# Scratch placement for summing repeated experts' gates across heads, split between the retrieval phase and the expert sweeps

A Trainium2 kernel in raw Bass, reviewed for correctness before it was run.

## The reference

~~~python
import jax
import jax.numpy as jnp
from jax import lax
import numpy as np
D_MODEL = 1024
BATCH = 1
SEQ = 1024
DEPTH = 1
MIX_WIDTH = D_MODEL
GLA_WIDTH = MIX_WIDTH // 2
POOL_WIDTH = MIX_WIDTH - GLA_WIDTH
GLA_HEADS = 4
GLA_DV = GLA_WIDTH // GLA_HEADS
GLA_DK = GLA_DV // 2
GLA_KEY_WIDTH = GLA_HEADS * GLA_DK
GLA_GATE_RANK = 16
GLA_TAU = 16.0
GLA_CHUNK = 64
POOL_WINDOWS = (2, 4, 8, 16)
POOL_GROUPS = len(POOL_WINDOWS)
POOL_GROUP_WIDTH = POOL_WIDTH // POOL_GROUPS
PEER_HEADS = 8
PEER_NKEYS = 128
PEER_EXPERTS = PEER_NKEYS * PEER_NKEYS
PEER_QDIM = 256
PEER_HALF = PEER_QDIM // 2
PEER_TOPK = 16
PEER_TOKEN_BLOCK = 128
N_MOD = 6
EPS = 1e-6
IN_SIZES = (GLA_KEY_WIDTH, GLA_KEY_WIDTH, GLA_WIDTH, GLA_WIDTH, GLA_GATE_RANK, GLA_GATE_RANK, POOL_WIDTH)
IN_COLS = sum(IN_SIZES)
IN_SPLITS = tuple(int(s) for s in np.cumsum(IN_SIZES)[:-1])
kernel_name = "hybrid_gla_pool_peer_encoder_layer"
def rmsnorm(x, g):
    xf = x.astype(jnp.float32)
    y = xf * lax.rsqrt(jnp.mean(xf * xf, axis=-1, keepdims=True) + EPS)
    return (y * g.astype(jnp.float32)).astype(x.dtype)
def gla_chunked(q, k, v, log_a, strict):
    B, H, S, dk = q.shape
    dv = v.shape[-1]
    C = GLA_CHUNK
    n = S // C
    qc = q.reshape(B, H, n, C, dk).astype(jnp.float32)
    kc = k.reshape(B, H, n, C, dk).astype(jnp.float32)
    vc = v.reshape(B, H, n, C, dv).astype(jnp.float32)
    b = jnp.cumsum(log_a.reshape(B, H, n, C, dk), axis=3)
    b_last = b[:, :, :, -1:, :]
    q_dec = qc * jnp.exp(b)
    k_inv = kc * jnp.exp(-b)
    k_end = kc * jnp.exp(b_last - b)
    scores = jnp.einsum('bhnid,bhnjd->bhnij', q_dec, k_inv)
    mask = jnp.tril(jnp.ones((C, C), dtype=bool), k=-1 if strict else 0)
    scores = jnp.where(mask, scores, 0.0)
    o_intra = jnp.einsum('bhnij,bhnjv->bhniv', scores, vc)
    u = jnp.einsum('bhnjd,bhnjv->bhndv', k_end, vc)
    gamma = jnp.exp(b_last[:, :, :, 0, :])
    def step(state, inp):
        g_n, u_n = inp
        return g_n[..., None] * state + u_n, state
    init = jnp.zeros((B, H, dk, dv), jnp.float32)
    _, s_prev = lax.scan(step, init, (jnp.moveaxis(gamma, 2, 0), jnp.moveaxis(u, 2, 0)))
    s_prev = jnp.moveaxis(s_prev, 0, 2)
    o_inter = jnp.einsum('bhnid,bhndv->bhniv', q_dec, s_prev)
    return (o_intra + o_inter).reshape(B, H, S, dv)
def gla_group(q, k, v, r, af, ab, w_af, b_af, w_ab, b_ab, g_head):
    B, S, _ = q.shape
    def heads(t, d):
        return t.reshape(B, S, GLA_HEADS, d).transpose(0, 2, 1, 3)
    qh = heads(q, GLA_DK) * (GLA_DK ** -0.5)
    kh = heads(k, GLA_DK)
    vh = heads(v, GLA_DV)
    log_af = jax.nn.log_sigmoid((af @ w_af + b_af).astype(jnp.float32)) / GLA_TAU
    log_ab = jax.nn.log_sigmoid((ab @ w_ab + b_ab).astype(jnp.float32)) / GLA_TAU
    o_f = gla_chunked(qh, kh, vh, heads(log_af, GLA_DK), strict=False)
    o_b = jnp.flip(gla_chunked(jnp.flip(qh, 2), jnp.flip(kh, 2), jnp.flip(vh, 2),
                               jnp.flip(heads(log_ab, GLA_DK), 2), strict=True), 2)
    o = jnp.transpose(o_f + o_b, (0, 2, 1, 3)).astype(q.dtype)
    o = rmsnorm(o, g_head.reshape(GLA_HEADS, GLA_DV)).reshape(B, S, GLA_WIDTH)
    return o * jax.nn.silu(r)
def pool_group(p, w_pool, pool_scale):
    B, S, W = p.shape
    pf = p.astype(jnp.float32)
    cs = jnp.concatenate([jnp.zeros((B, 1, W), jnp.float32), jnp.cumsum(pf, axis=1)], axis=1)
    pos = jnp.arange(S)
    outs = []
    for gi, w in enumerate(POOL_WINDOWS):
        sl = slice(gi * POOL_GROUP_WIDTH, (gi + 1) * POOL_GROUP_WIDTH)
        lo = jnp.clip(pos - w // 2, 0, S)
        hi = jnp.clip(pos + w // 2, 0, S)
        seg = cs[:, :, sl]
        total = seg[:, hi] - seg[:, lo]
        count = (hi - lo).astype(jnp.float32)[None, :, None]
        outs.append(total / count - pf[:, :, sl])
    pooled = jnp.stack(outs, axis=2).astype(p.dtype)
    y = jnp.einsum('bsgc,gcd->bsgd', pooled, w_pool)
    return y.reshape(B, S, POOL_WIDTH) * pool_scale
def peer_ffn(h, w_q, sub_keys, u_tab, v_tab):
    B, S, D = h.shape
    T = B * S
    K = PEER_TOPK
    ht = h.reshape(T, D)
    q = (ht @ w_q).reshape(T, PEER_HEADS, 2, PEER_HALF)
    s = jnp.einsum('thpd,hpnd->thpn', q, sub_keys).astype(jnp.float32)
    vals, idx = lax.top_k(s, K)
    cand = vals[:, :, 0, :, None] + vals[:, :, 1, None, :]
    top_s, top_pos = lax.top_k(cand.reshape(T, PEER_HEADS, K * K), K)
    i1 = jnp.take_along_axis(idx[:, :, 0], top_pos // K, axis=-1)
    i2 = jnp.take_along_axis(idx[:, :, 1], top_pos % K, axis=-1)
    experts = (i1 * PEER_NKEYS + i2).reshape(T, PEER_HEADS * K)
    gates = jax.nn.softmax(top_s, axis=-1).reshape(T, PEER_HEADS * K)
    nb = T // PEER_TOKEN_BLOCK
    def block(args):
        xb, eb, gb = args
        a = jax.nn.gelu(jnp.einsum('td,ted->te', xb, u_tab[eb]), approximate=False)
        coeff = (gb * a.astype(jnp.float32)).astype(xb.dtype)
        return jnp.einsum('te,ted->td', coeff, v_tab[eb])
    y = lax.map(block, (ht.reshape(nb, PEER_TOKEN_BLOCK, D),
                        experts.reshape(nb, PEER_TOKEN_BLOCK, PEER_HEADS * K),
                        gates.reshape(nb, PEER_TOKEN_BLOCK, PEER_HEADS * K)))
    return y.reshape(B, S, D)
def setup_inputs(seed: int = 0) -> dict:
    key = jax.random.key(seed)
    ks = jax.random.split(key, 24)
    L, D = DEPTH, D_MODEL
    f32 = jnp.float32
    def nrm(k, shape, scale):
        return jax.random.normal(k, shape, f32) * scale
    def gain(k, shape):
        return 1.0 + 0.01 * jax.random.normal(k, shape, f32)
    return {
        "x": jax.random.normal(ks[0], (BATCH, SEQ, D), f32),
        "c": jax.random.normal(ks[1], (BATCH, D), f32),
        "w_mod": nrm(ks[2], (L, D, N_MOD * D), 0.5 * D ** -0.5),
        "b_mod": nrm(ks[3], (L, N_MOD * D), 0.01),
        "g_pre_mix": gain(ks[4], (L, D)),
        "g_post_mix": gain(ks[5], (L, D)),
        "w_in": nrm(ks[6], (L, D, IN_COLS), D ** -0.5),
        "w_alpha_f": nrm(ks[7], (L, GLA_GATE_RANK, GLA_KEY_WIDTH), GLA_GATE_RANK ** -0.5),
        "b_alpha_f": nrm(ks[8], (L, GLA_KEY_WIDTH), 0.01),
        "w_alpha_b": nrm(ks[9], (L, GLA_GATE_RANK, GLA_KEY_WIDTH), GLA_GATE_RANK ** -0.5),
        "b_alpha_b": nrm(ks[10], (L, GLA_KEY_WIDTH), 0.01),
        "g_gla_head": gain(ks[11], (L, GLA_WIDTH)),
        "w_pool": nrm(ks[12], (L, POOL_GROUPS, POOL_GROUP_WIDTH, POOL_GROUP_WIDTH), POOL_GROUP_WIDTH ** -0.5),
        "pool_scale": gain(ks[13], (L, POOL_WIDTH)),
        "w_out": nrm(ks[14], (L, MIX_WIDTH, D), MIX_WIDTH ** -0.5),
        "g_pre_ffn": gain(ks[15], (L, D)),
        "g_post_ffn": gain(ks[16], (L, D)),
        "w_peer_q": nrm(ks[17], (L, D, PEER_HEADS * PEER_QDIM), D ** -0.5),
        "peer_sub_keys": nrm(ks[18], (L, PEER_HEADS, 2, PEER_NKEYS, PEER_HALF), PEER_HALF ** -0.5),
        "peer_u": nrm(ks[19], (L, PEER_EXPERTS, D), D ** -0.5),
        "peer_v": nrm(ks[20], (L, PEER_EXPERTS, D), PEER_HEADS ** -0.5),
    }
def reference(x, c, w_mod, b_mod, g_pre_mix, g_post_mix, w_in, w_alpha_f, b_alpha_f, w_alpha_b, b_alpha_b,
              g_gla_head, w_pool, pool_scale, w_out, g_pre_ffn, g_post_ffn, w_peer_q, peer_sub_keys,
              peer_u, peer_v):
    cond = jax.nn.silu(c)
    for l in range(DEPTH):
        mod = cond @ w_mod[l] + b_mod[l]
        sh1, sc1, gt1, sh2, sc2, gt2 = [m[:, None, :] for m in jnp.split(mod, N_MOD, axis=-1)]
        h = rmsnorm(x, g_pre_mix[l]) * (1 + sc1) + sh1
        z = h @ w_in[l]
        q, k, v, r, af, ab, p = jnp.split(z, IN_SPLITS, axis=-1)
        o_gla = gla_group(q, k, v, r, af, ab, w_alpha_f[l], b_alpha_f[l], w_alpha_b[l], b_alpha_b[l],
                          g_gla_head[l])
        o_pool = pool_group(p, w_pool[l], pool_scale[l])
        mix = jnp.concatenate([o_gla.astype(x.dtype), o_pool.astype(x.dtype)], axis=-1) @ w_out[l]
        x = x + gt1 * rmsnorm(mix, g_post_mix[l])
        h2 = rmsnorm(x, g_pre_ffn[l]) * (1 + sc2) + sh2
        y = peer_ffn(h2, w_peer_q[l], peer_sub_keys[l], peer_u[l], peer_v[l])
        x = x + gt2 * rmsnorm(y, g_post_ffn[l])
    return x
_drawn_inputs = setup_inputs
def setup_inputs(seed=0):
    import zlib
    import numpy as np
    out = dict(_drawn_inputs(seed))
    spreads = {}
    factors = {'g_pre_mix': 2.835,
     'g_post_mix': 3.119,
     'b_alpha_f': 7.443,
     'b_alpha_b': 6.528,
     'g_gla_head': 4.303,
     'pool_scale': 3.539,
     'g_post_ffn': 8.0}
    for name, (base, spread) in spreads.items():
        noise = np.random.default_rng([zlib.crc32(name.encode()), seed]).standard_normal(out[name].shape)
        drawn = base * np.exp(spread * noise) if base else spread * noise
        out[name] = jnp.asarray(drawn.astype(out[name].dtype))
    for name, factor in factors.items():
        out[name] = (out[name] * factor).astype(out[name].dtype)
    return out
~~~

## The kernel before

This version read memory that it had not written, or went out of bounds:

~~~text
RuntimeError: Attempt to read data for sbuf tensor cand_rest_3540 (id: 125) accessed memory that's potentially conflicting with
  - repeats_3577 (line 129, 
~~~

Parts that the change does not touch are left out, as marked.

~~~python
from contextlib import ExitStack
import numpy as np
import concourse.bass as bass
from concourse import mybir
F32 = mybir.dt.float32
F32R = mybir.dt.float32r
U32 = mybir.dt.uint32
ALU = mybir.AluOpType
ACT = mybir.ActivationFunctionType
AX = mybir.AxisListType.X
P = 128
D = 1024
S = 1024
KC = D // P
TT = S // P
HALF = 512
N_MOD = 6
EPS = 1e-6
GLA_HEADS, GLA_DK, GLA_DV = 4, 64, 128
PAIRS = GLA_HEADS // 2
CHUNK = 64
NCHUNK = S // CHUNK
TAU = 16.0
RANK = 16
WINDOWS = (2, 4, 8, 16)
PAD = WINDOWS[-1] // 2
HEADS, NKEYS, TOPK = 8, 128, 16
QTILES = 2 * HEADS
LOWEST = -3.0e38
N = NKEYS
CHOSEN = HEADS * TOPK
CAND = TOPK + (TOPK - 1) * TOPK // 2
EARLY = 3
GATHERED = 4
LATE = TT - EARLY
DENSE = TT - GATHERED
GATHERED_TILES = tuple(LATE + s if s < EARLY else DENSE + s - EARLY for s in range(GATHERED))
DTOK = DENSE * P
HEAD_TILES = DENSE - 1
HEAD_GROUP = 2
HEAD_EXPS_AT = (7, 11, 15)
SUMS_IN_RETRIEVAL = {2: (1,), 4: (2,), 5: (3,)}
SUMS_FROM, SUMS_EVERY = 9, 2
LATE_SUMS = [(h, c) for h in range(4, HEADS) for c in range(HEAD_TILES)]
LAST_SUMS_FROM = 47
STAGES = 4
RAWS, SPLITS, GELUS, ACTS, ROWS = 4, 3, 3, 4, 7
TURN = 8
ROUND = 6
TOPK_STAGES = 13
PAIRS_OF_HEADS = HEADS // 2
TOPK_TILES = TT - HEAD_TILES
TOPK_ORDER = tuple(t - HEAD_TILES for t in (HEAD_TILES, *GATHERED_TILES))
HEADS_STAGES = ((0, 1), (2, 3), (4, 5, 6), (7, 8, 9), (10, 11), (12,))
HEADS_LAST = len(HEADS_STAGES)
STEP_STAGES = ((0, 1), (2,), (3,), (4, 5), (6, 7), (8, 9), (10,), (11,), (12,))
PAIR_STEPS = len(STEP_STAGES)
SOFTMAX_AT = PAIRS_OF_HEADS * PAIR_STEPS
TOPK_FROM, TOPK_PERIOD = 7, 40
AG = 2 * DTOK
ZERO_TILES = 16
DENSE_FROM = 2 * N - 8
DENSE_ORDER = (2, 3, 0, 1)
POOL_ADDS = 2
ROWS_FROM, PICKS, BEATS = 133, 4, 4
ROW_EVERY = (5 / 12, 7 / 12)
PICKS_FROM, PICKS_AHEAD = N + 0.75, 12
LEAD = (1.5, 2.5)
VECS = [("b_mod", N_MOD * KC), ("g_pre_mix", KC), ("g_post_mix", KC), ("b_alpha_f", PAIRS),
        ("b_alpha_b", PAIRS), ("g_gla_head", GLA_HEADS), ("pool_scale", 4), ("g_pre_ffn", KC), ("g_post_ffn", KC)]
VCOL = {}
for _name, _n in VECS:
    VCOL[_name] = (sum(n for _, n in VCOL.values()), _n)
NVEC = sum(n for _, n in VECS)
MOD_TILES = N_MOD * KC
MOD_FIRST = 2 * KC
MOD_AT, MOD_GROUP = (3, 4, 5, 7, 8, 10, 11), 5
QKRP = 12
EXP_AT, SCAN_AT, SCANS_BY = (3, 6), (6, 9), 9
QUERY_TILES = (1, 2)
XN_GROUPS = ((0, 1, 2), (3, 4, 5), (6, 7))
def split_hi(act, hi, raw):
    return act.activation(hi, raw, ACT.Copy)
def split_lo(dve, lo, raw, hi):
    return dve.tensor_tensor(lo, raw, hi.bitcast(F32), ALU.subtract)
def tile_product(pe, acc, w_hi, w_lo, a_hi, a_lo, halves=(0, 1), chunks=range(KC)):
    for k in chunks:
        wh, wl = w_hi[:, k * P:(k + 1) * P], w_lo[:, k * P:(k + 1) * P]
        for w, a, first, last in ((wh, a_hi, k == 0, False), (wh, a_lo, False, False), (wl, a_hi, False, k == KC - 1)):
            for half in halves:
                cols = slice(half * HALF, (half + 1) * HALF)
                done = pe.matmul(acc[:, cols], w, a[:, k, cols], start=first, stop=last)
    return done
class Layer:
    def __init__(self, nc, t_in, out):
        self.nc, self.i, self.out = nc, t_in, out
def layer(nc, t_in, out):
    g = Layer(nc, t_in, out)
    with ExitStack() as ctx:
        def sem(name):
            return ctx.enter_context(nc.semaphore(name))
        def small(name, shape, dt=F32):
            return ctx.enter_context(nc.sbuf_tensor(name, shape, dt))
        g.sem = sem
        g.x1_d = nc.dram_tensor("x1_d", (TT, P, D), F32, kind="Internal").ap()
        g.s_d = nc.dram_tensor("s_d", (TOPK_TILES, HEADS // 2, P, 2, 2, NKEYS), F32, kind="Internal").ap()
        g.act_early = nc.dram_tensor("act_early", (NKEYS, P, EARLY * P), F32, kind="Internal").ap()
        if GATHERED > EARLY:
            g.act_last = nc.dram_tensor("act_last", (NKEYS, P, (GATHERED - EARLY) * P), F32, kind="Internal").ap()
        g.act_gates = nc.dram_tensor("act_gates", (NKEYS, P, AG), F32, kind="Internal").ap()
        g.gate_rows_d = nc.dram_tensor("gate_rows_d", (1, 2 * D), F32, kind="Internal").ap()
        g.consts = small("consts", [P, 4 * P])
        g.ident, g.iota = g.consts[:, 0:P], g.consts[:, P:2 * P]
        g.mask_f, g.mask_b = g.consts[:, 2 * P:3 * P], g.consts[:, 3 * P:4 * P]
        g.vecs = small("vecs", [P, NVEC])
        g.vec = lambda name: g.vecs[:, VCOL[name][0]:VCOL[name][0] + VCOL[name][1]]
        g.mod = small("mod", [P, N_MOD * KC])
        g.scale1 = small("scale1", [P, KC])
        g.scale2 = small("scale2", [P, KC])
        g.gate_cols = small("gate_cols", [P, 2 * KC])
        g.gate_rows = small("gate_rows", [P, 2, D])
        g.ssq = small("ssq", [P, 4 * TT])
        g.rstd = small("rstd", [P, 4 * TT])
        g.eps = small("eps", [P, 1])
        g.token_col = small("token_col", [P, GATHERED])
        base = nc.sbuf_base
        base = (base() if callable(base) else base)
        base = (base + 1023) // 1024 * 1024
        g.at = lambda name, kb, shape, dt=F32: nc.alloc_sbuf_tensor_at(name, shape, dt, offset=base + int(kb * 1024))
        g.a_hi = g.at("a_hi", 128, [P, KC, S], F32R)
        g.a_lo = g.at("a_lo", 160, [P, KC, S], F32R)
        projections(g)
        attention(g)
        g.early.close()
        with nc.psum_tensor("mix0", [P, D], F32) as mix0, nc.psum_tensor("mix1", [P, D], F32) as mix1:
            g.mps = [mix0, mix1]
            mix_out(g)
            experts(g)
def mod_column(g, dve, col, w):
    return dve.scalar_tensor_tensor(w, w, 1.0, g.silu_row[:], ALU.mult, ALU.mult, accum_out=g.mod[:, bass.ds(col, 1)])
def modulation(g):
    nc, i = g.nc, g.i
    x = g.at("x", 0, [P, TT, D])
    pairs = [g.at(f"w_mod{s}", kb, [P, 2, D]) for s, kb in enumerate((32, 40, 48, 56, 92, 116))]
    w_mod = [pairs[k % len(pairs)] for k in range(KC)]
    hf = [g.at(f"hf{s}", 104 + 4 * s, [P, S]) for s in range(2)]
    junk = g.at("junk_a", 112, [P, D])
    junk_v = [g.at(f"junk_a{n}", 160 + 4 * n, [P, D]) for n in range(len(XN_GROUPS))]
    shift_scale = g.at("scale_bias", 195.25, [P, KC])
    g.silu_row = g.at("silu_row", 124, [P, D])
    g.early = ExitStack()
    g.early_sems = []
    def sem(name):
        g.early_sems.append(g.early.enter_context(nc.semaphore(name)))
        return g.early_sems[-1]
    consts_in, vecs_in, c_in = sem("consts_in"), sem("vecs_in"), sem("c_in")
    x_in = [sem(f"x_in{t}") for t in range(TT)]
    w_mod_in = [sem(f"w_mod_in{k}") for k in range(KC)]
    silu_ready, eps_ready, ssq_ready, squares_ready, root_ready, rstd_ready, xn_ready = (sem(n) for n in (
        "silu_ready", "eps_ready", "ssq_ready", "squares_ready", "root_ready", "rstd_ready", "xn_ready"))
    cols_ready, turned, hf_ready, a_hi_ready, a_lo_ready = (sem(n) for n in (
        "cols_ready", "turned", "hf_ready", "a_hi_ready", "a_lo_ready"))
    g.w_raw = [g.at(f"w_raw{s}", 68 + 4 * s, [P, D]) for s in range(2)]
    g.w_hi = [g.at(f"w_hi{s}", kb, [P, D], F32R) for s, kb in enumerate((76, 80, 24))]
    g.w_lo = [g.at(f"w_lo{s}", kb, [P, D], F32R) for s, kb in enumerate((84, 88, 28))]
    g.w_raw_in = [g.sem(f"w_raw_in{s}") for s in range(2)]
    g.w_hi_ready, g.w_lo_ready, g.tile_done = g.sem("w_hi_ready"), g.sem("w_lo_ready"), g.sem("z_done")
    g.a_lo_ready, g.cols_ready = a_lo_ready, cols_ready
    g.banks = ExitStack()
    g.acc = [g.banks.enter_context(nc.psum_tensor(f"acc{n}", [P, S], F32)) for n in range(2)]
    tp = [g.banks.enter_context(nc.psum_tensor(f"turn{n}", [P, S], F32)) for n in range(2)]
    g.turn_banks = tp
    def sync(sp):
        def load_columns(k):
            src = i["w_mod"].rearrange("(s n) p d -> n p s d", n=KC)[k, :, 0:2, :]
            sp.dma_start(w_mod[k][:], src).then_inc(w_mod_in[k], 16)
        sp.dma_start(g.silu_row[:], i["c"].to_broadcast([P, D])).then_inc(c_in, 16)
        for t in range(TT):
# ... lines 179 to 302 left out
def projections(g):
# ... lines 304 to 329 left out
    POOL_AT = {1: 0, 3: 1, 4: 2, 6: 3}
# ... lines 331 to 334 left out
    VP = KC * HALF // D
# ... lines 336 to 551 left out
END_ORDER = (1, 0)
def attention(g):
# ... lines 554 to 582 left out
    with ExitStack() as banks:
        bank = lambda name: banks.enter_context(nc.psum_tensor(name, [P, 4, P], F32))
        sps = banks.enter_context(nc.psum_tensor("sps", [P, 2, 2, 4, P], F32))
# ... lines 586 to 761 left out
MIX_ORDER = (4, 5, 6, 7, 0, 1, 2, 3)
WO_SLOTS, WO_AHEAD = 6, 4
def mix_out(g):
# ... lines 765 to 783 left out
    with ExitStack() as banks:
        otp = [banks.enter_context(nc.psum_tensor(f"otp{n}", [P, KC, P], F32)) for n in range(2)]
# ... lines 786 to 944 left out
                tile_product(pe, mps[n], g.wq_hi[n], g.wq_lo[n], g.a_hi, g.a_lo, halves=(0,))
def retrieval_weights(g):
    g.wq_raw = [g.at(f"wq_raw{s}", 116 + 4 * s, [P, D]) for s in range(2)]
    g.wq_hi = [g.at(f"wq_hi{s}", 32 + 4 * s, [P, D], F32R) for s in range(2)]
    g.wq_lo = [g.at(f"wq_lo{s}", 40 + 4 * s, [P, D], F32R) for s in range(2)]
    g.wq_in = [g.sem(f"wq_in{s}") for s in range(2)]
    g.wq_hi_ready, g.wq_lo_ready = g.sem("wq_hi_r"), g.sem("wq_lo_r")
def split_query(g, act, s):
    act.wait_ge(g.wq_in[s], 16)
    split_hi(act, g.wq_hi[s][:], g.wq_raw[s][:]).then_inc(g.wq_hi_ready, 1)
def split_query_lo(g, dve, s):
    dve.wait_ge(g.wq_hi_ready, s + 1)
    split_lo(dve, g.wq_lo[s][:], g.wq_raw[s][:], g.wq_hi[s][:]).then_inc(g.wq_lo_ready, 1)
def topk_buffers(g):
    g.vals = g.at("vals", 102, [P, HEAD_TILES, 2, TOPK])
    g.s_rest = g.at("s_rest", 102.375, [P, HEAD_TILES, 2, NKEYS])
    g.cand = g.at("cand", 105.375, [P, HEAD_TILES, CAND])
    g.tops = g.at("tops", 107, [P, HEAD_TILES, TOPK])
    g.idx = g.at("idx", 107.25, [P, HEAD_TILES, 2, TOPK + 1], U32)
    g.pos = g.at("pos", 107.75, [P, HEAD_TILES, TOPK], U32)
    g.hilo = g.at("hilo", 108, [P, HEAD_TILES, TOPK, 2], U32)
    g.match = g.at("match", 108.5, [P, HEAD_TILES * TOPK * 2, TOPK + 1])
    g.cand_rest = g.at("cand_rest", 108.5, [P, HEAD_TILES, CAND])
def topk_stage(g, dve, stage, scores, tops_out, chosen_out, read_all, done):
    n = len(scores)
    cs = range(n)
    vals, rest, idx, cand, tops, pos, hilo = g.vals, g.s_rest, g.idx, g.cand, g.tops, g.pos, g.hilo
    spare, match = g.cand_rest, g.match[:, 0:n * TOPK * 2]
    dve.drain()
    if stage == 0:
        for c in cs:
            for p in range(2):
                dve.max(vals[:, c, p, 0:8], scores[c][p])
    elif stage == 1:
        for c in cs:
            for p in range(2):
                dve.max_index(idx[:, c, p, 1 - p:9 - p], vals[:, c, p, 0:8], scores[c][p])
                last = dve.match_replace(rest[:, c, p, :], vals[:, c, p, 0:8], scores[c][p], LOWEST)
        last.then_inc(read_all, 1)
    elif stage == 2:
        for c in cs:
            for p in range(2):
                dve.max(vals[:, c, p, 8:16], rest[:, c, p, :])
        dve.tensor_copy(idx[:, 0:n, 0, 0:1], idx[:, 0:n, 0, 1:2])
    elif stage == 3:
        for c in cs:
            for p in range(2):
                dve.max_index(idx[:, c, p, 9 - p:17 - p], vals[:, c, p, 8:16], rest[:, c, p, :])
        dve.tensor_tensor(cand[:, 0:n, 0:TOPK], vals[:, 0:n, 0, 0:1].to_broadcast([P, n, TOPK]), vals[:, 0:n, 1, :], ALU.add)
        later = [P, n, TOPK - 1, TOPK // 2]
        dve.tensor_tensor(cand[:, 0:n, TOPK:].rearrange("p c (a b) -> p c a b", b=TOPK // 2),
                          vals[:, 0:n, 0, 1:].unsqueeze(3).to_broadcast(later),
                          vals[:, 0:n, 1, 0:TOPK // 2].unsqueeze(2).to_broadcast(later), ALU.add)
    elif stage == 4:
        for c in cs:
            dve.max(tops[:, c, 0:8], cand[:, c, :])
    elif stage == 5:
        for c in cs:
            dve.max_index(pos[:, c, 0:8], tops[:, c, 0:8], cand[:, c, :])
            dve.match_replace(spare[:, c, :], tops[:, c, 0:8], cand[:, c, :], LOWEST)
    elif stage == 6:
        for c in cs:
            dve.max(tops[:, c, 8:16], spare[:, c, :])
    elif stage == 7:
        for c in cs:
            dve.max_index(pos[:, c, 8:16], tops[:, c, 8:16], spare[:, c, :])
        dve.tensor_copy(tops_out, tops[:, 0:n, :])
    elif stage == 8:
        dve.tensor_scalar(hilo[:, 0:n, :, 0], pos[:, 0:n, :], 3, None, ALU.logical_shift_right)
        dve.tensor_scalar(hilo[:, 0:n, :, 1], pos[:, 0:n, :], float(TOPK), 8.0, ALU.is_lt, ALU.mult)
    elif stage == 9:
        dve.scalar_tensor_tensor(hilo[:, 0:n, :, 1], hilo[:, 0:n, :, 1], 7, pos[:, 0:n, :], ALU.bitwise_or, ALU.bitwise_and)
    elif stage == 10:
        full = [P, n * TOPK * 2, TOPK + 1]
        dve.tensor_tensor(match, hilo[:, 0:n].rearrange("p c k l -> p (c k l)").unsqueeze(2).to_broadcast(full),
                          g.iota[:, 0:TOPK + 1].unsqueeze(1).to_broadcast(full), ALU.is_equal)
    elif stage == 11:
        full = [P, n, TOPK, 2 * (TOPK + 1)]
        each = match.rearrange("p (c k l) i -> p c k (l i)", k=TOPK, l=2)
        dve.tensor_tensor(each, each, idx[:, 0:n].rearrange("p c l i -> p c (l i)").unsqueeze(2).to_broadcast(full), ALU.mult)
    else:
        dve.tensor_reduce(chosen_out, match, AX, ALU.add).then_inc(done, 1)
def head_stage(g, dve, h, stage):
    scores = [[g.stage[(2 * h + p) % STAGES][:, c, :] for p in range(2)] for c in range(HEAD_TILES)]
    topk_stage(g, dve, stage, scores, g.tops_r[:, :, h, :], g.chosen_r[:, h].rearrange("p c k l -> p (c k l)"),
               g.heads_read, g.heads_done)
def pair_stage(g, dve, x, pair, stage):
    work = g.s_work[(x * PAIRS_OF_HEADS + pair) % 2]
    scores = [[work[:, c, p, :] for p in range(2)] for c in range(2)]
    heads = slice(2 * pair, 2 * pair + 2)
    topk_stage(g, dve, stage, scores, g.tops_a[:, x % 2, heads, :],
               g.chosen_a[:, x % 2, heads].rearrange("p h k l -> p (h k l)"), g.pairs_read, g.pairs_done)
def shift_topk(g, dve, gates, tops, n):
    dve.drain()
    dve.tensor_tensor(gates, tops, tops[:, :, 0:1].to_broadcast([P, n, TOPK]), ALU.subtract).then_inc(g.shifted, 1)
def group_heads(b):
    return slice(HEAD_GROUP * b, HEAD_GROUP * (b + 1))
def shift_heads(g, dve, b):
    tops, gates = g.tops_r[:, :, group_heads(b), :], g.gates_d[:, 0:HEAD_TILES, group_heads(b), :]
    dve.drain()
    dve.tensor_tensor(gates, tops, tops[:, :, :, 0:1].to_broadcast([P, HEAD_TILES, HEAD_GROUP, TOPK]), ALU.subtract)\
       .then_inc(g.heads_shifted, 1)
def exp_heads(g, act, b):
    gates = g.gates_d[:, 0:HEAD_TILES, group_heads(b), :]
    act.wait_ge(g.heads_shifted, b + 1)
    act.activation(gates, gates, ACT.Exp).then_inc(g.heads_exps, 1)
def finish_heads(g, dve, b):
    gates = g.gates_d[:, 0:HEAD_TILES, group_heads(b), :]
    norm = g.norm[:, 0:HEAD_TILES * HEAD_GROUP].rearrange("p (c h) -> p c h", h=HEAD_GROUP)
    dve.wait_ge(g.heads_exps, b + 1)
    dve.tensor_reduce(norm, gates, AX, ALU.add)
    for h in range(HEAD_GROUP * b, HEAD_GROUP * (b + 1)):
        dve.scalar_tensor_tensor(g.sidx[:, 0:HEAD_TILES, h, :], g.chosen_r[:, h, :, :, 1], float(NKEYS), g.chosen_r[:, h, :, :, 0],
                                 ALU.mult, ALU.add)
    dve.drain()
    dve.reciprocal(norm, norm)
    for c in range(HEAD_TILES):
        slots = g.sidx[:, c, group_heads(b), :]
        dve.tensor_scalar(slots, slots, float(AG), g.gate_col[:, c:c + 1], ALU.mult, ALU.add)
    dve.drain()
    dve.tensor_tensor(gates, gates, norm.unsqueeze(3).to_broadcast([P, HEAD_TILES, HEAD_GROUP, TOPK]), ALU.mult)\
       .then_inc(g.scatter_ready, 1)
def norm_topk(g, dve, gates, n, turn):
    norm = g.norm[:, 0:n]
    dve.wait_ge(g.exps, turn + 1)
    dve.tensor_reduce(norm, gates, AX, ALU.add)
    dve.drain()
    dve.reciprocal(norm, norm)
    dve.drain()
    return dve.tensor_tensor(gates, gates, norm.unsqueeze(2).to_broadcast([P, n, TOPK]), ALU.mult)
def gate_sums(g, t, h):
    return (g.sums_head[:, t, h - 1, :] if t < HEAD_TILES else g.sums_last[:, h - 1, :]) if h else g.gates_d[:, t, 0, :]
def sum_repeats(g, dve, t, h):
    before = h * TOPK
    full = [P, TOPK, before]
    same = g.repeats[:, 0:TOPK * before].rearrange("p (a b) -> p a b", b=before)
    earlier = lambda a: a[:, t, 0:h, :].rearrange("p h k -> p (h k)").unsqueeze(1).to_broadcast(full)
    dve.drain()
    dve.tensor_tensor(same, g.sidx[:, t, h, :].unsqueeze(2).to_broadcast(full), earlier(g.sidx), ALU.is_equal)
    dve.drain()
    dve.tensor_tensor(same, same, earlier(g.gates_d), ALU.mult)
    dve.drain()
    dve.tensor_reduce(g.repeated[:], same, AX, ALU.add)
    dve.drain()
    dve.tensor_tensor(gate_sums(g, t, h), g.repeated[:], g.gates_d[:, t, h, :], ALU.add).then_inc(g.summed, 1)
def chosen_rows(g, dve, s, chosen):
    dve.scalar_tensor_tensor(g.eidx[:, s, :].rearrange("p (h k) -> p h k", k=TOPK), chosen[:, :, :, 1], float(NKEYS),
                             chosen[:, :, :, 0], ALU.mult, ALU.add)
    dve.drain()
    return dve.tensor_scalar(g.aidx[:, s, :], g.eidx[:, s, :], float((EARLY if s < EARLY else GATHERED - EARLY) * P),
                             g.token_col[:, s:s + 1], ALU.mult, ALU.add)
def scatter_slots(g, dve, chosen):
    slots = g.sidx[:, HEAD_TILES]
    dve.scalar_tensor_tensor(slots, chosen[:, :, :, 1], float(NKEYS), chosen[:, :, :, 0], ALU.mult, ALU.add)
    dve.drain()
    return dve.tensor_scalar(slots, slots, float(AG), g.gate_col[:, HEAD_TILES:HEAD_TILES + 1], ALU.mult, ALU.add)
def token_numbers(g, dve):
    dve.scalar_tensor_tensor(g.match[:].rearrange("p a b -> p (a b)")[:, 0:P], g.ident, 1.0, g.iota, ALU.mult, ALU.mult,
                             accum_out=g.token_col[:, 0:1])
    dve.drain()
    for s in range(1, GATHERED):
        dve.tensor_scalar(g.token_col[:, s:s + 1], g.token_col[:, 0:1], float(s % EARLY * P), None, ALU.add)
    for t in range(DENSE):
        dve.tensor_scalar(g.gate_col[:, t:t + 1], g.token_col[:, 0:1], float(DTOK + t * P), None, ALU.add)
def topk_turn(m):
    x, at = divmod(m - TOPK_FROM, TOPK_PERIOD)
    return (x, at) if m >= TOPK_FROM and x < TOPK_TILES else (None, None)
def stores_of(m):
    return 1 if m < N or LATE == DENSE else 2
def acts_stored(last, s):
    return 16 * sum(stores_of(m) for m in range(s, last + 1, GELUS))
def rows_by(m):
    if m < ROWS_FROM:
        return 0
    late = 2 * N - 1
    rows = 12 * (min(m, late) - ROWS_FROM + 1) // 5
    return min(GATHERED * CHOSEN, rows + max(0, m - late) * 12 // 7)
def row_issue(e):
    key_rows = rows_by(2 * N - 1)
    if e < key_rows:
        return ROWS_FROM + e * ROW_EVERY[0] - LEAD[0]
    return max(row_issue(key_rows - 1), 2 * N + (e - key_rows) * ROW_EVERY[1] - LEAD[1])
def picks_by(e):
    return min(GATHERED * CHOSEN, PICKS_AHEAD + e + 1) if e >= 0 else 0
def last_row_at(s):
    return next(m for m in range(3 * N) if rows_by(m) >= (s + 1) * CHOSEN)
def expert_buffers(g):
    nc, sem = g.nc, g.sem
    g.q = [g.at(f"q{s}", 4 * s, [P, S]) for s in range(2)]
    g.keys = g.at("keys", 8, [P, QTILES, NKEYS])
    g.stage = [g.at(f"stage{s}", 16 + 4 * s, [P, TT, NKEYS]) for s in range(STAGES)]
    g.tops_r = g.at("tops_r", 48, [P, HEAD_TILES, HEADS, TOPK])
    g.chosen_r = g.at("chosen_r", 49.5, [P, HEADS, HEAD_TILES, TOPK, 2])
    topk_buffers(g)
    free_hi_r = g.at("free_hi_r", 128, [P, KC, S], F32R)
    g.ys = [g.at(f"ys{n}", 28 + 4 * n, [P, D]) for n in range(2)]
    g.x1_row = g.at("x1_row", 124, [P, D])
    g.rows = [g.at(f"rows{s}", (0, 4, 8, 12, 16, 20, 24)[s], [P, D]) for s in range(ROWS)]
    g.total = g.at("total", 40, [P, D])
    g.picked_gates = g.at("picked_gates", 44, [P, GATHERED, CHOSEN])
    g.picked_act = g.at("picked_act", 46, [P, GATHERED * CHOSEN])
    g.raw = [g.at(f"raw{s}", 54 + 4 * s, [P, D]) for s in range(RAWS)]
    g.hi = [g.at(f"hi{s}", 70 + 4 * s, [P, D], F32R) for s in range(SPLITS)]
    g.lo = [g.at(f"lo{s}", 82 + 4 * s, [P, D], F32R) for s in range(SPLITS)]
    g.gelu = [g.at(f"gelu{s}", 94 + 2.5 * s, [P, LATE * P]) for s in range(GELUS)]
    g.zeros = g.at("zeros", 94, [P, DTOK])
    g.gates_d = g.at("gates_d", 124, [P, DENSE, HEADS, TOPK])
    g.sidx = g.at("sidx", 126, [P, DENSE, HEADS, TOPK], U32)
    g.norm = g.at("norm", 194, [P, HEAD_TILES * HEADS])
    g.coef = g.at("coef", 194.25, [P, 2, TURN])
    g.gate_col = g.at("gate_col", 194.5, [P, DENSE])
    g.sums_last = g.at("sums_last", 194.75, [P, HEADS - 1, TOPK])
    g.repeated = g.at("repeated", 195.25, [P, TOPK])
    g.sums_head = g.at("sums_head", 52.5, [P, HEAD_TILES, HEADS - 1, TOPK])
    g.repeats = g.at("repeats", 108.5, [P, TOPK * (HEADS - 1) * TOPK])
    g.chosen_a = g.at("chosen_a", 120, [P, 2, HEADS, TOPK, 2])
    g.tops_a = g.at("tops_a", 122, [P, 2, HEADS, TOPK])
    g.s_work = [g.at(f"s_work{s}", 36 + 2 * s, [P, 2, 2, NKEYS]) for s in range(2)]
    g.eidx = g.at("eidx", 192, [P, GATHERED, CHOSEN], U32)
    g.aidx = g.at("aidx", 118, [P, GATHERED, CHOSEN], U32)
    g.ag_in = [g.at(f"ag_in{s}", 102 + 4 * s, [P, AG]) for s in range(ACTS)]
    g.cf = [g.at(f"cf{s}", (52, 48)[s], [P, DTOK]) for s in range(2)]
    g.c_hi = [g.at("c_hi0", 50, [P, DTOK], F32R)[:], *(free_hi_r[:, k, HALF:] for k in (0, 1))]
    g.c_lo = [g.at("c_lo0", 36, [P, DTOK], F32R)[:], *(free_hi_r[:, k, HALF:] for k in (2, 3))]
    g.junk = g.at("junk_y", 94, [P, D])
    g.x1_dense = [g.at(f"x1_dense{t}", 160 + 4 * t, [P, D]) for t in range(DENSE)]
    g.y = g.rows[0:DENSE]
    g.keys_in = sem("keys_in")
    g.s_stored = [sem(f"s_stored{s}") for s in range(STAGES)]
    g.q_done, g.q_out, g.s_done, g.s_out = (sem(n) for n in ("q_done", "q_out", "s_done", "s_out"))
    g.heads_read, g.heads_done, g.pairs_read, g.pairs_done = (sem(n) for n in (
        "heads_read", "heads_done", "pairs_read", "pairs_done"))
    g.raw_in = [sem(f"raw_in{s}") for s in range(RAWS)]
    g.hi_ready, g.lo_ready, g.tile_done, g.gelu_done = (sem(n) for n in ("hi_ready", "lo_ready", "tile_done", "gelu_done"))
    g.act_stored = [sem(f"act_stored{s}") for s in range(GELUS)]
    g.s_in = [sem(f"s_in{s}") for s in range(2)]
    g.shifted, g.exps, g.beats = sem("shifted"), sem("exps"), sem("beats")
    g.heads_shifted, g.heads_exps, g.scatter_ready, g.zeros_ready, g.zeros_stored = (sem(n) for n in (
        "heads_shifted", "heads_exps", "scatter_ready", "zeros_ready", "zeros_stored"))
    g.summed = sem("summed")
    g.scattered = [sem(f"scattered{t}") for t in range(DENSE)]
    g.chosen_ready, g.coef_ready, g.rows_done = (sem(n) for n in ("chosen_ready", "coef_ready", "rows_done"))
    g.picked_in = [sem(f"picked_in{s}") for s in range(PICKS)]
    g.rows_in = [sem(f"rows_in{s}") for s in range(ROWS)]
    g.total_ready, g.total_ssq, g.total_root, g.total_scaled, g.total_out, g.total_stored, g.x1_row_in = (sem(n) for n in (
        "total_ready", "total_ssq", "total_root", "total_scaled", "total_out", "total_stored", "x1_row_in"))
    g.ag_in_sem = [sem(f"ag_in_sem{s}") for s in range(ACTS)]
    g.cf_ready, g.chi_ready, g.clo_ready, g.x1_dense_in = (sem(n) for n in ("cf_r", "chi_r", "clo_r", "x1_dense_in"))
    g.y_summed, g.y_ssq, g.y_root, g.y_scaled, g.y_added, g.y_out, g.y_stored = (sem(n) for n in (
        "y_summed", "y_ssq", "y_root", "y_scaled", "y_added", "y_out", "y_stored"))
def load_raw(g, sp, m):
    src = g.i["u"][m % N] if m < 2 * N else g.i["v"][m - 2 * N]
    sp.dma_start(g.raw[m % RAWS][:], src).then_inc(g.raw_in[m % RAWS], 16)
def load_act_gates(g, sp, n):
    sp.dma_start(g.ag_in[n % ACTS][:], g.act_gates[n]).then_inc(g.ag_in_sem[n % ACTS], 16)
def split_expert_hi(g, act, m):
    act.wait_ge(g.raw_in[m % RAWS], 16 * (m // RAWS + 1))
    if m >= SPLITS:
        act.wait_ge(g.tile_done, m - SPLITS + 1)
    split_hi(act, g.hi[m % SPLITS][:], g.raw[m % RAWS][:]).then_inc(g.hi_ready, 1)
def split_expert_lo(g, dve, m):
    dve.wait_ge(g.hi_ready, m + 1)
    split_lo(dve, g.lo[m % SPLITS][:], g.raw[m % RAWS][:], g.hi[m % SPLITS][:]).then_inc(g.lo_ready, 1)
def expert_product(g, pe, m, later=0):
    pe.wait_ge(g.lo_ready, m + 1 + later)
    if m >= 2:
        pe.wait_ge(g.gelu_done, m - 1 + later)
    else:
        pe.wait_ge(g.q_out, QTILES - 1 + m)
    acc, w_hi, w_lo = g.mps[m % 2], g.hi[m % SPLITS], g.lo[m % SPLITS]
    if m < N:
        parts = [(acc[:, 0:EARLY * P], slice(LATE * P, S))]
    elif LATE * P <= HALF:
        parts = [(acc[:, 0:LATE * P], slice(0, LATE * P))]
    else:
        wide = LATE * P // 2
        parts = [(acc[:, half * HALF:half * HALF + wide], slice(half * wide, (half + 1) * wide)) for half in range(2)]
    for k in range(KC):
        wh, wl = w_hi[:, k * P:(k + 1) * P], w_lo[:, k * P:(k + 1) * P]
        for w, a, first, last in ((wh, g.a_hi, k == 0, False), (wh, g.a_lo, False, False), (wl, g.a_hi, False, k == KC - 1)):
            for dst, cols in parts:
                done = pe.matmul(dst, w, a[:, k, cols], start=first, stop=last)
        if m >= N and k % 2 and k < KC - 1:
            done.then_inc(g.beats, 1)
    done.then_inc(g.tile_done, 1)
def retrieval_sync(g, sp):
    i = g.i
    sp.dma_start(g.keys[:], i["keys"]).then_inc(g.keys_in, 16)
    for m in range(RAWS):
        load_raw(g, sp, m)
    def store(n):
        sp.wait_ge(g.s_out, n + 1)
        pair, head, lane = n // 4, n // 2 % 2, n % 2
        sp.dma_start(g.s_d[:, pair, :, head, lane, :].rearrange("t p m -> p t m"), g.stage[n % STAGES][:, HEAD_TILES:, :])\
          .then_inc(g.s_stored[n % STAGES], 16)
    def clear_gates(j):
        tables = g.act_gates[j * ZERO_TILES:(j + 1) * ZERO_TILES, :, DTOK:].rearrange("n p c -> p n c")
        sp.dma_start(tables, g.zeros[:].unsqueeze(1).to_broadcast([P, ZERO_TILES, DTOK])).then_inc(g.zeros_stored, 16)
    sp.wait_ge(g.zeros_ready, 1)
    for n in range(QTILES):
        if n + 2 < QTILES:
            sp.wait_ge(g.wq_lo_ready, n + 1)
            sp.dma_start(g.wq_raw[n % 2][:], i["w_q"][n + 2]).then_inc(g.wq_in[n % 2], 16)
        if n < N // ZERO_TILES:
            clear_gates(n)
        if n:
            store(n - 1)
    store(QTILES - 1)
def retrieval_scalar(g, act):
    def stage_out(n):
        act.wait_ge(g.s_done, n + 1)
        if n >= STAGES:
            act.wait_ge(g.s_stored[n % STAGES], 16 * (n // STAGES))
            act.wait_ge(g.heads_read, (n - STAGES) // 2 + 1)
        act.activation(g.stage[n % STAGES][:], g.sps[n % 2], ACT.Copy).then_inc(g.s_out, 1)
    for n in range(QTILES):
        act.wait_ge(g.q_done, n + 1)
        act.activation(g.q[n % 2][:], g.mps[n % 2][:], ACT.Copy).then_inc(g.q_out, 1)
        if n + 2 < QTILES:
            act.wait_ge(g.wq_in[n % 2], 16 * (n // 2 + 2))
            split_hi(act, g.wq_hi[n % 2][:], g.wq_raw[n % 2][:]).then_inc(g.wq_hi_ready, 1)
        else:
            split_expert_hi(g, act, n + 2 - QTILES)
        if n:
            stage_out(n - 1)
        if n in HEAD_EXPS_AT:
            exp_heads(g, act, HEAD_EXPS_AT.index(n))
    stage_out(QTILES - 1)
def retrieval_vector(g, dve):
    def split(n):
        dve.wait_ge(g.wq_hi_ready, n + 1)
        split_lo(dve, g.wq_lo[n % 2][:], g.wq_raw[n % 2][:], g.wq_hi[n % 2][:]).then_inc(g.wq_lo_ready, 1)
    def split_ahead(n):
        if n < QTILES:
            split(n)
        else:
            split_expert_lo(g, dve, n - QTILES)
    token_numbers(g, dve)
    dve.memset(g.idx[:], 0)
    for n in (2, 3):
        split(n)
    for h in range(HEADS - 1):
        split_ahead(2 * h + 4)
        dve.wait_ge(g.s_out, 2 * h + 2)
        for stage in range(TOPK_STAGES):
            if stage == 8:
                split_ahead(2 * h + 5)
            if stage == 4 and h and h % HEAD_GROUP == 0:
                finish_heads(g, dve, h // HEAD_GROUP - 1)
            if stage == 4:
# ... lines 1295 to 1393 left out
def sweeps_scalar(g, act):
# ... lines 1395 to 1411 left out
    def split_coefficients(n):
        act.wait_ge(g.cf_ready, n + 1)
        if n == 0:
            act.wait_ge(g.heads_done, HEADS)
        if n >= SPLITS:
            act.wait_ge(g.tile_done, 2 * N + n - SPLITS + 1)
# ... lines 1418 to 1429 left out
    for m in range(3 * N):
# ... lines 1431 to 1434 left out
        if m == HEADS_LAST + 1:
            exp_heads(g, act, HEADS // HEAD_GROUP - 1)
        x, at = topk_turn(m)
        if x is not None and at == SOFTMAX_AT + 1:
# ... lines 1439 to 1450 left out
def sweeps_vector(g, dve):
    def topk_steps(m):
# ... lines 1453 to 1463 left out
        elif at == SOFTMAX_AT:
            shift_topk(g, dve, gates, g.tops_a[:, x % 2], HEADS)
        elif at == SOFTMAX_AT + 2:
            norm_topk(g, dve, gates, HEADS, x)
            if x == 0:
                scatter_slots(g, dve, g.chosen_a[:, x % 2]).then_inc(g.scatter_ready, 1)
            else:
                chosen_rows(g, dve, x - 1, g.chosen_a[:, x % 2]).then_inc(g.chosen_ready, 1)
    def first_tiles(m):
        if m < HEADS_LAST:
            for stage in HEADS_STAGES[m]:
                head_stage(g, dve, HEADS - 1, stage)
        if m == HEADS_LAST:
            shift_heads(g, dve, HEADS // HEAD_GROUP - 1)
        if m == HEADS_LAST + 2:
            finish_heads(g, dve, HEADS // HEAD_GROUP - 1)
        step, odd = divmod(m - SUMS_FROM, SUMS_EVERY)
        if odd == 0 and 0 <= step < len(LATE_SUMS):
            sum_repeats(g, dve, LATE_SUMS[step][1], LATE_SUMS[step][0])
        step, odd = divmod(m - LAST_SUMS_FROM, SUMS_EVERY)
        if odd == 0 and 0 <= step < HEADS - 1:
            sum_repeats(g, dve, HEAD_TILES, step + 1)
    def add_row(e):
# ... lines 1487 to 1554 left out
def sweeps_gpsimd(g, pool):
# ... lines 1556 to 1595 left out
    pool.memset(g.zeros[:], 0.0).then_inc(g.zeros_ready, 1)
    for head in range(HEADS):
        if head == 0:
            pool.wait_ge(g.zeros_stored, 16 * N // ZERO_TILES)
            pool.wait_ge(g.scatter_ready, 1)
        for t in range(HEAD_TILES):
            if head:
                pool.wait_ge(g.summed, (head - 1) * HEAD_TILES + t + 1)
            scatter_gates(t, head)
    pool.wait_ge(g.scatter_ready, HEADS // HEAD_GROUP + 1)
    for head in range(HEADS):
        if head:
            pool.wait_ge(g.summed, HEAD_TILES * (HEADS - 1) + head)
        scatter_gates(HEAD_TILES, head)
    act_complete(N - 1)
# ... lines 1611 to 1656 left out
def experts(g):
    nc = g.nc
    expert_buffers(g)
    with nc.psum_tensor("sps_all", [P, 2, TT, NKEYS], F32) as sps_all, nc.Block() as block:
# ... lines 1661 to 1684 left out
def lay_out(a):
# ... lines 1686 to 1698 left out
    j, t = np.meshgrid(np.arange(P), np.arange(P), indexing="ij")
    same = j // CHUNK == t // CHUNK
    consts = np.concatenate([np.eye(P), np.broadcast_to(np.arange(P), (P, P)), same & (j <= t), same & (j > t)], 1)
    reset = np.broadcast_to((np.arange(S) % CHUNK != 0), (P, S))
    pos = np.r_[0:PAD, S - PAD:S]
# ... lines 1704 to 1723 left out
def kernel(**inputs):
# ... lines 1725 to 1728 left out
    t_in = {n[3:]: nc.dram_tensor(n, a.shape, F32, kind="ExternalInput").ap() for n, a in arrays.items()}
    out = nc.dram_tensor("out", (S, D), F32, kind="ExternalOutput").ap()
# ... lines 1731 to 1734 left out
~~~

## The change

For each of the first four token tiles, the kernel adds the gates of earlier heads that chose the same expert, so that each head's scatter writes a running total. The comparison scratch for these sums used to share its bytes with the top-k scratch, which is live across several sweep steps. The change keeps a small scratch there for the sums done during retrieval (heads 1 to 3 of the first three tiles). All other sums move to a second scratch at the bottom of the arena, where the query tiles are dead and the gathered rows have not yet arrived.

~~~diff
--- before.py
+++ after.py
@@ -39,8 +39,9 @@
 HEAD_TILES = DENSE - 1
 HEAD_GROUP = 2
 HEAD_EXPS_AT = (7, 11, 15)
 SUMS_IN_RETRIEVAL = {2: (1,), 4: (2,), 5: (3,)}
+EARLY_SUMS = [(h, c) for h in (1, 2, 3) for c in range(HEAD_TILES)]
 SUMS_FROM, SUMS_EVERY = 9, 2
 LATE_SUMS = [(h, c) for h in range(4, HEADS) for c in range(HEAD_TILES)]
 LAST_SUMS_FROM = 47
 STAGES = 4
@@ -1076,9 +1077,9 @@
     return (g.sums_head[:, t, h - 1, :] if t < HEAD_TILES else g.sums_last[:, h - 1, :]) if h else g.gates_d[:, t, 0, :]
 def sum_repeats(g, dve, t, h):
     before = h * TOPK
     full = [P, TOPK, before]
-    same = g.repeats[:, 0:TOPK * before].rearrange("p (a b) -> p a b", b=before)
+    same = (g.repeats if (h, t) in EARLY_SUMS else g.repeats_late)[:, 0:TOPK * before].rearrange("p (a b) -> p a b", b=before)
     earlier = lambda a: a[:, t, 0:h, :].rearrange("p h k -> p (h k)").unsqueeze(1).to_broadcast(full)
     dve.drain()
     dve.tensor_tensor(same, g.sidx[:, t, h, :].unsqueeze(2).to_broadcast(full), earlier(g.sidx), ALU.is_equal)
     dve.drain()
@@ -1155,9 +1156,10 @@
     g.gate_col = g.at("gate_col", 194.5, [P, DENSE])
     g.sums_last = g.at("sums_last", 194.75, [P, HEADS - 1, TOPK])
     g.repeated = g.at("repeated", 195.25, [P, TOPK])
     g.sums_head = g.at("sums_head", 52.5, [P, HEAD_TILES, HEADS - 1, TOPK])
-    g.repeats = g.at("repeats", 108.5, [P, TOPK * (HEADS - 1) * TOPK])
+    g.repeats = g.at("repeats", 108.5, [P, TOPK * 3 * TOPK])
+    g.repeats_late = g.at("repeats_late", 0, [P, TOPK * (HEADS - 1) * TOPK])
     g.chosen_a = g.at("chosen_a", 120, [P, 2, HEADS, TOPK, 2])
     g.tops_a = g.at("tops_a", 122, [P, 2, HEADS, TOPK])
     g.s_work = [g.at(f"s_work{s}", 36 + 2 * s, [P, 2, 2, NKEYS]) for s in range(2)]
     g.eidx = g.at("eidx", 192, [P, GATHERED, CHOSEN], U32)
~~~

## The check

The check is the build for the chip, then a run in the instruction-level simulator with its race detector on. The run must end, and the outputs must be finite and agree with the reference within bounds. The ways it can end:

A. it passes
B. a data race: two accesses to the same memory (SBUF, PSUM or DRAM) that nothing orders, a PSUM bank conflict among them
C. a semaphore race: a wait that different increments can meet, or an increment or clear that is not ordered with a wait and can change what the wait sees
D. deadlock or hang: instructions wait on each other for ever, whether the build finds the cycle, the simulator stops, or the run times out
E. NaN or inf turns up in an output or on the way
F. wrong values: finite, but they differ from the reference by more than the check allows
G. a read of memory that was never written or still holds another tile's data, or an access out of bounds
H. the build refuses the kernel: no space, an operand or instruction that the hardware rules do not allow, or a check of the builder such as low-precision accumulation
I. the chip stops the program with an error

## The review, before the run

**What failed before.** `cand_rest`, `match` and `repeats` all start at 108.5 KB. In the sweeps, top-k stages are spread over steps by `STEP_STAGES`. With `TOPK_FROM` = 7, stages (4,5) run at m=10 and (6,7) at m=11. Stage 5 writes `cand_rest` and stages 6 and 7 read it. `LATE_SUMS` runs at m=9, 11, …, 31, so a sum could overwrite `cand_rest` between its write and its reads. `match`, live across stages 10 to 12, was exposed in the same way.

**Routing.** `EARLY_SUMS` holds (h, t) for h in 1..3 and t in 0..2, and the lookup `(h, t) in EARLY_SUMS` uses the same order.
- `LATE_SUMS` has h ≥ 4, so it goes to `repeats_late`.
- The last tile's sums have t = `HEAD_TILES` = 3, so they go to `repeats_late` even for h = 1..3.
- No sum done in the sweeps touches 108.5 KB any more.

**Sizes.** The early scratch needs at most 16·48 = 768 floats and is allocated 16·3·16 = 768. The late one needs 16·112 = 1792 floats, or 7 KB, at 0 to 7 KB.

**Early sums in retrieval.** They sit under `if stage == 4`. At that point the previous head's `match` was consumed by stage 12, and this head's `cand_rest` is not written until stage 5. `topk_stage` and `sum_repeats` both open with `dve.drain()`. Stage 5 rewrites every `cand_rest` row before stage 6 reads it. Safe, provided the omitted lines there hold only these sums.

**Late scratch against q0/q1 (0 to 8 KB).** ACT writes `q` and PE reads it for the scores.
- PE's last read is followed by `s_done`; ACT waits for that in `stage_out(15)` before it goes on to the sweeps.
- DVE reaches m=9 only after `split_expert_lo` has waited on `hi_ready` counts that ACT produces after `stage_out(15)`.
- The last PE read is therefore ordered before the first DVE write at m=9. Older users of these bytes were already replaced by the `q` writes.

**Late scratch against rows0/rows1 (0 to 8 KB).** Gathered rows land here, starting near m=131.
- The last sum is at m = 47+12 = 59.
- Before any later Pool work, Pool passes `pool.wait_ge(g.summed, HEAD_TILES * (HEADS - 1) + head)`, which is 28 for head 7. That equals 9 + 12 + 7 increments.
- In `sum_repeats` the final read of `same` is drained before the instruction that increments `summed`.
- Rows also need `eidx`, written at about m=85. `g.y` aliases the same rows and comes later still.
- No other buffer in `expert_buffers` lies below 8 KB.

**Counts and order of sums.** Retrieval gives heads 1, 2, 3, then 4 to 7, each over three tiles. This matches `(head - 1) * HEAD_TILES + t + 1`. Gates are normalised first: `finish_heads` runs for group 0 at h=2, group 1 at h=4, group 2 at h=6 and group 3 at m=8. The last tile is ready at m=45, before m=47.

**Hazards inside a sum.** A drain separates each dependent pair, and the next sum drains before overwriting `same`. `repeated` has its own bytes, at 195.25 KB.

**Numerics.** Slot numbers reach at most 16383·1024+1023 = 2^24−1, so the fp32 comparison is exact. The arithmetic of the sums is unchanged.

**Other overlays seen.** `ag_in` covers the top-k scratch, but the last top-k turn ends near m=205, before the dense phase at 248. `sums_head` lies under `cf0`, which is written only in that late phase.

**Least trusted.** The earlier version stopped with an error, probably near m=11, so the rest of the sweep has less evidence behind it. Ordering there depends on omitted lines: `c_hi`/`c_lo` over columns 512 and up of `a_hi`, the scatters against activation stores into `act_gates`, and the reuse of `zeros` by `gelu0`. The change touches none of these.

Chances: A 0.71, B 0.06, C 0.02, D 0.04, E 0.01, F 0.06, G 0.07, H 0.02, I 0.01.

Forecast: A

## The result

The version passed the check.

## Why

**The two runs decide the main point.** The earlier version stopped on a read of `cand_rest_3540` whose bytes conflicted with `repeats_3577`. Nothing but the scratch placement changed, and the new version passed. The shared bytes at 108.5 KB were the fault, and separating the sweep sums from them was enough.

**Why sharing failed in the sweeps.** `STEP_STAGES` puts stages (4, 5) one step before (6, 7), so `cand_rest` must survive from one step to the next. With `TOPK_FROM` = 7 and one entry per trip, the first pair of heads has these stages at m=10 and 11, and the second pair at m=19 and 20.

`LATE_SUMS` runs on odd m from 9 to 31. If a trip's sum comes before its top-k steps, the sum at m=11 falls between stages 5 and 6. If it comes after, the sum at m=19 does. Either order collides. `match`, live over stages 10 to 12, was exposed as well: in the second order the sum at m=13 would have spoiled it before stage 11 read it at m=14. A message that names `cand_rest` therefore points to the first order and to m=11.

**Why sharing is still allowed in retrieval.** There a head's stages run as one loop, and the sums appear to hang on the last `if stage == 4`, whose body is left out. The previous head's `match` is already reduced, and stage 5 rewrites every row of `cand_rest` that stages 6 and 7 read. The scratch needs 16·48 = 768 floats, exactly the new `TOPK * 3 * TOPK`.

**Routing.** `(g.repeats if (h, t) in EARLY_SUMS else g.repeats_late)` uses the same order as the list.
- Had the lookup been `(t, h)`, every retrieval sum with t = 0 would have missed the list. It would have written over part of `q0`, at most 3 KB, while that tile was still in use (not run).
- Had the test been `h < 4`, the last tile's sum for head 3, at m=51, would have gone to 108.5 KB. The next turn's stages 6 and 7 also fall at m=51, so a sum ahead of them would have repeated the old fault (not run).

**The new home, 0 to 7 KB.** The bytes belong to `q0`/`q1` before and to `rows0`/`rows1` after.
- Before: ACT passes `act.wait_ge(g.s_done, n + 1)` for the last query tile before it raises the last `s_out` and goes on to the sweeps. By m=9 the Vector engine has passed `dve.wait_ge(g.heads_exps, b + 1)` in the `finish_heads` of m=8, for a count that ACT raises in the sweeps, after that.
- After: the last sum is at m = 47 + 2·6 = 59. Pool cannot go past `pool.wait_ge(g.summed, HEAD_TILES * (HEADS - 1) + head)` until `summed` reaches 28 = 9 + 12 + 7. The last read of `same` is drained before the instruction that raises `summed`. By the schedule formula the first gathered row comes at m = 131.5.

The largest sum needs 16·112 = 1792 floats, 7 KB, which ends below `keys` at 8 KB. Leaving the late scratch at 768 floats would have made the slice for head 4, 1024 floats, too long (not run).

**Numbers.** Slots reach 16383·1024 + 1023 = 2^24 − 1, so comparing them in fp32 is exact.

**What is not settled.** The message as printed does not give the trip of the earlier read; that it names `cand_rest` and not `match` only points to m=11. The order of sums and top-k steps within a trip, and the issue of the gathered rows, lie in lines left out; the pass is the evidence that they do not collide with the new scratch.

## On a chip

No chip run is shown. `sum_repeats` rests on `dve.drain()` between dependent Vector instructions. The Trainium skill's VectorE page reports stale same-engine reads on trn2 when nothing but the built-in pipeline flush separates two instructions, and its PSUM page says an explicit drain waits until the engine is idle; that this is enough for these short sums was not tested on silicon.

## The review in hindsight

The forecast was right. What decided it was following the scratch at its new address through both neighbours in time. The chain `s_done`, `stage_out`, `hi_ready` covers the side of the query tiles; the sweep's `hi_ready` waits lie in lines left out, but `heads_exps` at m=8 gives the same order in printed lines. The count of 28 on `summed` covers the side of the gathered rows, if Pool issues them after it, which the printed lines do not show. The review also checked that the last tile's sums for heads 1 to 3 leave the small scratch, which a test on the head alone would have missed.

The guess "probably near m=11" fits the message. It needs a trip's sum to precede its top-k steps, which the printed lines do not show; but in the other order `match` would have been read spoiled first, at m=14, and the message names `cand_rest`. Comparing the second pair of heads, with stages (4, 5) at m=19 and (6, 7) at m=20, shows a collision in the other order too. The diagnosis then no longer depends on that order. The forecast was not affected.

## What to carry to other kernels

When two scratch buffers share bytes, check the sharing separately in each schedule that uses them. An overlay that is safe where a sequence of stages runs in one loop can fail where the same stages are spread over steps with other work between them. When scratch moves to a new address, name the last user before it and the first user after it, and find what orders each, such as a semaphore count. Check too that the test choosing between two buffers covers every caller, here the last tile as well as the late heads.
